# A change to a kernel

A Trainium2 kernel in Tile. Each change is traced through the code before it is run; then its result is given, and at the end why.

## The inputs

From the reference program:

~~~python
D_MODEL = 1024
BATCH = 1
SEQ = 256
DEPTH = 2
GRID_W = 64
CTX_LEN = 256
RWKV_HEAD = 64
RWKV_WIDTH = D_MODEL
RWKV_HEADS = RWKV_WIDTH // RWKV_HEAD
LORA_W = 64
LORA_A = 64
LORA_G = 160
GN_EPS = RWKV_HEAD * 1e-5
CONV_CH = D_MODEL
CONV_K = 31
PEER_HEADS = 8
PEER_NKEYS = 128
PEER_EXPERTS = PEER_NKEYS * PEER_NKEYS
PEER_QDIM = 256
PEER_HALF = PEER_QDIM // 2
PEER_TOPK = 16
PEER_CHUNK = 256
N_BRANCH = 2
NORM_EPS = 1e-6
LN_EPS = 1e-5
P_RWKV = 3 * RWKV_WIDTH + 2 * LORA_W + 2 * LORA_A + LORA_G
P_CONV = 2 * CONV_CH
P_GATE = N_BRANCH * D_MODEL
P_IN = P_RWKV + P_CONV + P_GATE
RWKV_SPLITS = (RWKV_WIDTH, 2 * RWKV_WIDTH, 3 * RWKV_WIDTH,
               3 * RWKV_WIDTH + LORA_W, 3 * RWKV_WIDTH + 2 * LORA_W,
               3 * RWKV_WIDTH + 2 * LORA_W + LORA_A, 3 * RWKV_WIDTH + 2 * LORA_W + 2 * LORA_A)
kernel_name = 'hybrid_rwkv7_conformer_peer_flow_block'
~~~

The reference program's inputs, by name, type and shape:

~~~text
x: float32 [1, 256, 1024]
c: float32 [1, 1024]
ctx: float32 [1, 256, 1024]
c_ctx: float32 [1024]
ada_w: float32 [2, 1024, 6144]
ada_b: float32 [2, 6144]
norm1_g: float32 [2, 1024]
norm2_g: float32 [2, 1024]
w_in: float32 [2, 1024, 7584]
shift_mu: float32 [2, 2, 3488]
w0: float32 [2, 2, 1024]
w2: float32 [2, 2, 64, 1024]
a0: float32 [2, 2, 1024]
a2: float32 [2, 2, 64, 1024]
g2: float32 [2, 160, 1024]
k_k: float32 [2, 1024]
k_a: float32 [2, 1024]
r_k: float32 [2, 16, 64]
lnx_g: float32 [2, 1024]
lnx_b: float32 [2, 1024]
w_oA: float32 [2, 1024, 1024]
conv_w: float32 [2, 31, 1024]
cnorm_g: float32 [2, 1024]
cnorm_b: float32 [2, 1024]
w_oB: float32 [2, 1024, 1024]
gate_b: float32 [2, 2048]
w_out: float32 [2, 1024, 1024]
w_q: float32 [2, 1024, 2048]
sub_keys: float32 [2, 8, 2, 128, 128]
peer_u: float32 [2, 16384, 1024]
peer_v: float32 [2, 16384, 1024]
final_g: float32 [1024]
~~~

## The kernel

This version passes the check below. Parts that the changes do not touch are left out, as marked.

~~~python
from contextlib import ExitStack
import numpy as np
import concourse.bass as bass
import concourse.tile as tile
from concourse import mybir
from concourse._compat import with_exitstack
F32 = mybir.dt.float32
FR = mybir.dt.float32r
U32 = mybir.dt.uint32
I32 = mybir.dt.int32
AF = mybir.ActivationFunctionType
OP = mybir.AluOpType
AX = mybir.AxisListType
PSUM = bass.MemoryType.PSUM
DRAM = bass.MemoryType.DRAM
P = 128
D = 1024
KT = 8
SEQ = 256
HEAD = 64
CH = 64
NKEY = 128
NH = 8
TOPK = 16
# ... lines 25 to 44 left out
def constants():
    c = np.zeros((P, NCST), np.float32)
    def put(name, a):
        o, n = CST[name]
        c[: a.shape[0], o:o + n] = a.reshape(a.shape[0], n)
    put("ident", np.eye(P, dtype=np.float32))
# ... lines 51 to 58 left out
    put("maskq", ((a < b) & (a // 16 == b // 16)).astype(np.float32))
    put("maskb", (a // 16 == np.arange(2)[None]).astype(np.float32))
    put("iota", np.tile(np.arange(P, dtype=np.float32), (P, 1)))
    put("rst", np.tile((np.arange(256) % CH != 0).astype(np.float32), (P, 1)))
    return c
# ... lines 64 to 71 stand in the diff
def body(ctx: ExitStack, tc: tile.TileContext, I, out):
    nc = tc.nc
    pe, act, dve, pool, sp = nc.tensor, nc.scalar, nc.vector, nc.gpsimd, nc.sync
    mm = pe.matmul
    const = ctx.enter_context(tc.tile_pool(name="const", bufs=1))
    wst = ctx.enter_context(tc.tile_pool(name="wst", bufs=2))
    dram = ctx.enter_context(tc.tile_pool(name="dram", bufs=1, space=DRAM))
# ... lines 79 to 82 left out
    ident, bdones, maskw, maska, maskd, maskq, maskb, iota, rst = (C(n) for n in (
        "ident", "bdones", "maskw", "maska", "maskd", "maskq", "maskb", "iota", "rst"))
    heads = (slice(0, 64), slice(64, 128))
# ... lines 86 to 92 left out
    def new_x(src, sl=slice(0, 512)):
# ... lines 94 to 101 left out
    def split(src, hi, lo, eng=None):
# ... lines 103 to 108 left out
    def split_w(src, n=P, pool_w=wst):
# ... lines 110 to 113 left out
    def load_w(src, pool_w=wst):
# ... lines 115 to 118 left out
        (wh, wl), (xh, xl) = w, x
# ... lines 120 to 129 left out
    def seqs(ap):
        return ap.rearrange("p (s t) -> p s t", t=SEQ)
# ... lines 132 to 149 left out
    def ada(l, nt, sil, pool_s, pool_w=wst, wtag="wraw", wbufs=2):
        _, V, mod, _ = LAYER[l]
        s0 = 0 if l == 0 or nt < 16 else 1
# ... lines 153 to 158 left out
    def mod_scale(l, i, ks=slice(0, KT)):
# ... lines 160 to 163 left out
        s0 = l * i
# ... lines 165 to 169 left out
        mm(ps, ones, sq, start=k == 0, stop=k == KT - 1)
# ... lines 171 to 174 left out
    for l in range(2):
        _, _, mod, AB = LAYER[l]
        both = l == 0
        full = slice(0, 512)
        lat = slice(256, 512)
        em = full if both else lat
        EN = em.stop - em.start
        def norm_mod(tmp, sl, which, hi, lo, before=lambda k: None):
# ... lines 183 to 185 left out
                t = tmp.tile([P, 512], F32, tag="nt", name="nt")
# ... lines 187 to 200 left out
        with tc.tile_pool(name="ps1", bufs=2, space=PSUM) as ps1, tc.tile_pool(name="t1", bufs=2) as t1:
            if l == 0:
# ... lines 203 to 221 left out
                sp.dma_start(LAYER[1][0], I["vec"][1, :, 0:56])
                ssq = ps1.tile([P, 512], F32, tag="mm", name="ssq")
                for k in range(KT):
                    sq = t1.tile([P, 512], F32, tag="sq", name="sq")
                    sum_sq(ssq, sq, k, full)
                norm_mod(t1, full, 0, hhi, hlo, before)
            else:
                norm_mod(t1, full, 0, hhi, hlo)
        vec = const.tile([P, NVEC], F32, tag="vec", name="vec")
        sp.dma_start(vec, I["vec"][l])
        V = vec_of(vec)
        c0 = const.tile([P, 28], F32, tag="c0", name="c0")
        dve.tensor_tensor(c0, V("mu0", 0, 28), V("mu1", 0, 28), op=OP.add)
        dve.tensor_scalar(c0, c0, -1.0, 1.0, op0=OP.mult, op1=OP.add)
        oka = const.tile([P, 8], F32, tag="oka", name="oka")
        dve.tensor_scalar(oka, V("k_a", 0, 8), -1.0, 1.0, op0=OP.mult, op1=OP.add)
        h = (hhi, hlo)
        if l:
            xsrc = dram.tile([P, KT, 512], F32, name="xd")
            sp.dma_start(xsrc[:, :, lat], X[:, :, lat])
        xs.close()
        with tc.tile_pool(name="psR", bufs=1, space=PSUM) as pr, tc.tile_pool(name="rw", bufs=1) as rw:
            Tn = rw.tile([P, 16, 16], F32, name="Tn")
# ... lines 245 to 251 stand in the diff
            def proj(nt, sl, tag="mm"):
                n = sl.stop - sl.start
                w = load_w(I["w_main"][l, nt])
                ps = pr.tile([P, 512], F32, tag=tag, name="pj", bufs=2)
                dense(ps[:, :n], wk(w), xk(h, sl))
                return ps
            def shift(ps, col, n, o, np_=P):
                act.activation(o[:np_, :n], ps[:np_, :n], AF.Copy, scale=c0[:np_, col:col + 1])
                os, pv = seqs(o[:np_, :n]), seqs(ps[:np_, :n])
                dve.scalar_tensor_tensor(os[:, :, 1:], pv[:, :, :SEQ - 1], V("mu0", col)[:np_], os[:, :, 1:],
                                         op0=OP.mult, op1=OP.add)
                dve.scalar_tensor_tensor(os[:, :, :SEQ - 1], pv[:, :, 1:], V("mu1", col)[:np_], os[:, :, :SEQ - 1],
# ... lines 264 to 275 stand in the diff
                return rw.tile([P, 512], F32, tag="tmp", name=name, bufs=6)
            wa = {}
            for nt, nm in ((24, "w"), (25, "a")):
                ps = proj(nt, full)
                z = tmp("z" + nm)
                shift(ps, nt, 512, z)
                if nm == "w":
                    act.activation(z, z, AF.Tanh)
                xs2 = [rw.tile([P, 512], FR, name=f"{nm}x{d}") for d in range(2)]
                for d, hs in enumerate(heads):
                    split(z[hs], xs2[d][hs], xs2[d][heads[1 - d]])
                wa[nm] = xs2
            def dense_g(nt, sl, out):
                return dense_w(load_w(I["w_main"][l, nt]), sl, out)
            def dense_w(w, sl, out, m=P, x=h):
                n = sl.stop - sl.start
                (wh, wl), (xh, xl) = wk(w, m), xk(x, sl)
                ps = pr.tile([P, 512], F32, tag="dn", name="dn", bufs=2)
                for k in range(KT):
# ... lines 295 to 301 stand in the diff
                padc = rw.tile([P, 286], F32, tag="padc", name="padc")
                acc = rw.tile([P, 512], F32, tag="tx", name="acc")
                ux = rw.tile([P, SEQ], F32, tag="ux", name="ux")
                sg = rw.tile([P, 512], F32, tag="to", name="csg")
                pp = []
                yield from dense_g(34 + j, em, pp)
                act.activation(sg[:, :EN], pp[0][:, :EN], AF.Sigmoid)
                yield
                yield from dense_g(26 + j, em, pp)
                p1 = pp[1]
                if both:
                    pool.memset(padc[:, 0:15], 0.0)
                    pool.memset(padc[:, 271:286], 0.0)
                    dve.tensor_tensor(padc[:, 15:271], p1[:, 0:256], sg[:, 0:256], op=OP.mult)
                dve.tensor_tensor(ux, p1[:, EN - 256:EN], sg[:, EN - 256:EN], op=OP.mult)
# ... lines 317 to 319 left out
            def conv_sum(j):
                padc, acc, ux = CV.pop(j)
                cw = lambda k: V("conv_w", j * 31 + k)
                dve.tensor_scalar(acc[:, 256:512], ux, cw(15), None, op0=OP.mult)
                for i, o in enumerate((-3, -2, -1, 1, 2, 3)):
# ... lines 325 to 329 left out
                if both:
                    dve.tensor_scalar(acc[:, 0:256], padc[:, 0:256], cw(0), None, op0=OP.mult)
                    for k in range(1, 31):
                        dve.scalar_tensor_tensor(acc[:, 0:256], padc[:, k:k + 256], cw(k), acc[:, 0:256],
                                                 op0=OP.mult, op1=OP.add)
# ... lines 335 to 338 left out
            def gate(i):
                ps = []
                yield from dense_g(42 + i, em, ps)
                o = rw.tile([P, 512], F32, tag="gt", name="gt")
# ... lines 343 to 345 left out
            def lora_g(i):
                n = (128, 32)[i]
                raw = wst.tile([P, KT, P], F32, tag="wraw", name="wraw", bufs=2)
                sp.dma_start(raw[:, :, :n], I["w_g1"][l, :, :, i * P:i * P + n])
                ps = []
                yield from dense_w(split_w(raw[:, :, :n], n), em, ps, n)
                o = rw.tile([P, 512], F32, tag="gt", name="gz")
                shift(ps[0], 26 + i, EN, o, n)
                act.activation(o[:n, :EN], o[:n, :EN], AF.Sigmoid)
                act.dma_start(g1d[:n, i, em], o[:n, :EN])
                yield
# ... lines 357 to 368 stand in the diff
                        if i == 0:
                            first = x
                        else:
                            dve.tensor_tensor(a[:, :, em], (first if i == 1 else a)[:, :, em], x[:, :, em], op=OP.add)
                            yield
                    dve.tensor_tensor(a[:, 0, em], a[:, 0, em], a[:, 1, em], op=OP.add)
                    ps = pr.tile([P, 512], F32, tag="dn", name="lnp", bufs=2)
                    mm(ps[:, :EN], ones, a[:, 0, em], start=True, stop=True)
                    out.append(ps)
                    yield
                ps = []
                yield from total(lambda i: cv[i], ps)
                mu = tmp("mu")
                act.activation(mu[:, em], ps[0][:, :EN], AF.Copy, scale=1.0 / D)
                yield
                for k in range(KT):
                    x = cv[k // 2][:, k % 2, em]
                    dve.tensor_tensor(x, x, mu[:, em], op=OP.subtract)
# ... lines 387 to 393 stand in the diff
                yield from total(square, ps)
                rs = tmp("rs")
                act.activation(rs[:, em], ps[1][:, :EN], AF.Sqrt, bias=eps[:, 2:3], scale=1.0 / D)
                dve.reciprocal(rs[:, em], rs[:, em])
                yield
# ... lines 399 to 404 left out
            def conv_split():
                cv = CV.pop("out")
                chi = hp.tile([P, KT, 512], FR, tag="hi", name="chi")
                clo = hp.tile([P, KT, 512], FR, tag="lo", name="clo")
                CV["hl"] = (chi, clo)
                for k in range(KT):
                    split(cv[k // 2][:, k % 2, em], chi[:, k, :EN], clo[:, k, :EN])
                    yield
            def yb(n):
                g = tmp("gy")
                sp.dma_start(g[:, :EN], gtd[:, 8 + n, em])
                ps = []
                yield from dense_w(load_w(I["w_oB"][l, n]), slice(0, EN), ps, x=CV["hl"])
                dve.tensor_tensor(g[:, :EN], g[:, :EN], ps[0][:, :EN], op=OP.mult)
                pool.dma_start(gtd[:, 8 + n, em], g[:, :EN])
                yield
            def g2_load():
                g = CV["g"] = []
# ... lines 423 to 429 stand in the diff
                    sp.dma_start(z[:n, :EN], g1d[:n, i, em])
                    gh, gl = (rw.tile([P, 512], FR, tag=x, name="g1" + x, bufs=2) for x in "kr")
                    split(z[:n, :EN], gh[:n, :EN], gl[:n, :EN])
                    g.append((n, wh, wl, gh, gl))
                    yield
            def gg(j):
                if j == 0:
                    CV["o"] = [hp.tile([P, KT, 512], FR, tag=x, name="o" + x) for x in ("hi", "lo")]
                og = tmp("og")
                sp.dma_start(og[:, :EN], ogd[:, j, em])
                ps = pr.tile([P, 512], F32, tag="dn", name="gp", bufs=2)
                js = slice(j * P, j * P + P)
                for i, (n, wh, wl, gh, gl) in enumerate(CV["g"]):
                    mm(ps[:, :EN], wh[:n, js], gh[:n, :EN], start=i == 0, stop=False)
                    mm(ps[:, :EN], wh[:n, js], gl[:n, :EN], start=False, stop=False)
                    mm(ps[:, :EN], wl[:n, js], gh[:n, :EN], start=False, stop=i == 1)
                    yield
                dve.tensor_tensor(og[:, :EN], og[:, :EN], ps[:, :EN], op=OP.mult)
                split(og[:, :EN], *(o[:, j, :EN] for o in CV["o"]))
                yield
            def ada_early():
# ... lines 451 to 457 stand in the diff
                    sp.dma_start(t, I["c"][s:s + 1].to_broadcast([P, D]))
                    act.activation(t, t, AF.Silu)
                    sil.append(t)
                yield
                for nt in range(16, 16 + ADA_EARLY):
                    ada(0, nt, sil, pl)
                    yield
# ... lines 465 to 471 stand in the diff
                    shift(ps[0], nt, sl.stop - sl.start, x[:, sl])
                    res.append(x)
                    yield
                PRJ[j] = res
            def lora(j, up):
                js = slice(j * P, j * P + P)
                for nm in ("w", "a"):
                    wr = rw.tile([P, 2, P], F32, tag="lw", name="lw", bufs=1)
                    for hs in heads:
                        pool.dma_start(wr[hs], I[nm + "2"][l, :, :, js])
                    wh = rw.tile([P, 2, P], FR, tag="lwh", name="lwh", bufs=1)
                    wl = rw.tile([P, P], FR, tag="lwl", name="lwl", bufs=1)
                    act.copy(wh, wr)
                    for d, hs in enumerate(heads):
                        dve.tensor_sub(wl[hs], wr[hs, d], f32(wh)[hs, d])
                    for d, hs in enumerate(heads):
                        x = wa[nm][d]
                        ps = pr.tile([P, 512], F32, tag="mm", name="up", bufs=2)
                        mm(ps, wh[:, d], x, start=True, stop=False)
                        mm(ps, wl[hs], x[hs], start=False, stop=True)
                        s = tmp("s" + nm)
                        act.activation(s, ps, AF.Sigmoid, bias=V(nm + "0" + "fb"[d], j))
                        up[nm, d] = s
                        yield W_LORA
            def head_rms(sq, n, epsv, name, tag, out):
                nb = n // P
                cp = pr.tile([P, 4, 2], F32, tag=tag, name=name + "c", bufs=2)
                for b in range(nb):
                    mm(cp[:, b], sq[:, b * P:b * P + P], bdones[:, 0:P:64], start=True, stop=True)
                rc = rw.tile([P, 4, 2], F32, tag="rc" + tag, name=name + "r", bufs=2)
                if epsv is None:
                    act.activation(rc[:, :nb], cp[:, :nb], AF.Sqrt)
                    dve.tensor_scalar(rc[:, :nb], rc[:, :nb], 1e-12, None, op0=OP.max)
                else:
                    act.activation(rc[:, :nb], cp[:, :nb], AF.Sqrt, bias=epsv, scale=1.0 / HEAD)
                dve.reciprocal(rc[:, :nb], rc[:, :nb])
                yield W_RMS
                bc = pr.tile([P, 512], F32, tag=tag, name=name + "b", bufs=2)
                for b in range(nb):
                    rb = rw.tile([P, 2, HEAD], F32, tag="rb" + tag, name=name + "x")
                    dve.tensor_copy(rb, rc[:, b].unsqueeze(2).to_broadcast([P, 2, HEAD]))
# ... lines 513 to 519 stand in the diff
                q = tmp("q")
                act.activation(q, k, AF.Square, scale=V("k_k", j))
                yield from lora(j, up)
                rn = []
                yield from head_rms(q, 512, None, "rn", "mm", rn)
# ... lines 525 to 531 stand in the diff
                def c4(x):
                    return x.rearrange("p s (c t) -> p s c t", t=CH)
                def c22(x):
                    return x.rearrange("p s (m q t) -> p s m q t", q=2, t=CH)
                for d in range(2):
                    sg, a = up["w", d], up["a", d]
                    E = rw.tile([P, 8, CH + 1], F32, tag="E", name="E")
                    pool.memset(E[:, :, 0:1], 1.0)
                    cs = tmp("cs")
                    for s in range(2):
                        ss = slice(s * 256, s * 256 + 256)
                        dve.tensor_tensor_scan(cs[:, ss], rst, sg[:, ss] if d == 0 else sg[:, ss][:, ::-1], 0.0,
                                               op0=OP.mult, op1=OP.add)
                    csv = cs.rearrange("p (c t) -> p c t", t=CH)
                    act.activation(E[:, :, 1:], csv, AF.Exp, scale=-DECAY)
                    em_ = cs
# ... lines 548 to 555 stand in the diff
                    kd = tmp("kd")
                    dve.tensor_scalar(kd, a, V("k_a", j), oka[:, j:j + 1], op0=OP.mult, op1=OP.add)
                    nb = a
                    dve.scalar_tensor_tensor(nb, kk, -1.0, a, op0=OP.mult, op1=OP.mult)
                    yield W_VEC
                    bkv = bk.rearrange("p (s m) q t -> p s m q t", s=2)
                    dve.tensor_tensor(bkv[:, :, :, 1:3], c22(dv(nb)), c22(seqs(em_)), op=OP.mult)
                    yield W_VEC
                    dve.tensor_tensor(cv(kr[:, :, 0]), c4(dv(kk)), cv(E[:, :, 0:CH]), op=OP.mult)
# ... lines 565 to 567 left out
                    cs0 = em.start // CH
                    dve.tensor_tensor(bkv[:, :, :, 0::3], c22(dv(kd)), c22(seqs(em_)), op=OP.mult)
                    yield W_VEC
                    dve.tensor_tensor(cv(kr[:, cs0:, 1]), c4(dv(r, em)), cv(E[:, cs0:, 1:]), op=OP.mult)
                    yield W_VEC
# ... lines 573 to 583 stand in the diff
                dve.scalar_tensor_tensor(ks[:, em], ks[:, em], V("r_k", j), r[:, em], op0=OP.mult, op1=OP.mult)
# ... lines 585 to 591 stand in the diff
                    return rw.tile([P, 16, n], F32, tag="q" + (tag or name), name=name)
                def pt(name):
                    return pr.tile([P, 16, 32], F32, tag="mm", name=name, bufs=2)
                quads = [slice(q, q + 32) for q in (0, 64, 32, 96)]
                lo_ = [slice(0, 32), slice(64, 96)]
                hi_ = [slice(32, 64), slice(96, 128)]
                bcast = lambda m: m[:, None, :].to_broadcast([P, 16, 32])
                pd = pt("pd")
                for d in range(2):
                    for c in range(8):
                        for b in range(2):
                            for hh, hs in enumerate(heads):
# ... lines 604 to 611 stand in the diff
                dve.transpose(XR, Dq.rearrange("p c (b s) -> p s b c", b=2))
                yield W_SMALL
                dve.tensor_tensor(Xs, XR[:, :, 0:16], XR[:, :, 16:32], op=OP.add)
                dve.tensor_tensor(Dg, pd, bcast(maskd), op=OP.mult)
                yield W_SMALL
                po_ = pt("po")
                for d in range(2):
                    for c in range(8):
                        for hh, hs in enumerate(heads):
                            mm(po_[lo_[hh], d * 8 + c], BK[d][hs, c // 2, 1 + c % 2, 0:32], KR[d][hs, c, 0, 32:64],
# ... lines 622 to 624 left out
                for x in lo_:
                    act.copy(Of[x], po_[x])
                ex = extra()
                prod = sq("prod", tag="Dq").rearrange("p a b -> p (a b)")
                for t in range(1, 16):
                    pv = prod[:, :t * t].rearrange("p (j i) -> p j i", j=t)
                    dve.tensor_tensor(pv, Xs[:, t, None, 0:t].to_broadcast([P, t, t]),
                                      Tn[:, 0:t, 0:t].rearrange("p i j -> p j i"), op=OP.mult)
                    dve.tensor_reduce(Tn[:, t, 0:t], pv, axis=AX.X, op=OP.add)
                    yield W_TRI
                Tx, Ty = sq("Tx", tag="XR"), sq("Ty", tag="Dq")
                for b in range(2):
                    bs = slice(16 * b, 16 * b + 16)
# ... lines 638 to 667 left out
                for u in range(16):
                    for hh in range(2):
                        mm(pq[hi_[hh], u], Of[lo_[hh], u], T32[lo_[hh], u], start=True, stop=True)
                    if u % MU == MU - 1:
                        yield W_MRG * MU / 2
                for x in hi_:
                    act.copy(PB[x], pq[x])
                yield W_SMALL
                for x in lo_:
                    act.copy(TT[x, :, 0:32], Td[x])
                yield W_SMALL
                pq = pt("m5")
                for u in range(16):
                    for hh in range(2):
                        mm(pq[lo_[hh], u], PB[hi_[hh], u], Td[hi_[hh], u], start=True, stop=True)
                    if u % MU == MU - 1:
                        yield W_MRG * MU / 2
                for x in lo_:
                    act.copy(TT[x, :, 32:64], pq[x])
                yield W_SMALL
                for x in hi_:
                    act.copy(TT[x, :, 32:64], Td[x])
                yield W_SMALL
# ... lines 691 to 811 stand in the diff
                dve.scalar_tensor_tensor(xc[:, em], mp_[:, :EN], -1.0 / HEAD, o[:, em], op0=OP.mult, op1=OP.add)
                sq = rw.tile([P, 512], F32, tag="to", name="osq")
                act.activation(sq[:, em], xc[:, em], AF.Square)
                yield
                rs = []
                yield from head_rms(sq[:, em], EN, eps[:, 1:2], "gn", "mm", rs)
                dve.tensor_tensor(xc[:, em], xc[:, em], rs[0], op=OP.mult)
                yield
                dve.tensor_scalar(xc[:, em], xc[:, em], V("lnx_g", j), V("lnx_b", j), op0=OP.mult, op1=OP.add)
                yield
                dve.tensor_tensor(xc[:, em], xc[:, em], bon[:, em], op=OP.add)
                pool.dma_start(ogd[:, j, em], xc[:, em])
                yield
            jobs = []
            def job(gen, t0, t1, n, *needs):
                jobs.append([t0, t1, n, gen, needs, 0])
                return len(jobs) - 1
            def step(i):
                t0, t1, n, gen, needs, k = jobs[i]
                for d in needs if k == 0 else ():
                    while jobs[d][3] is not None:
# ... lines 833 to 838 left out
            def due(i):
                t0, t1, n, gen, needs, k = jobs[i]
                return t0 + (t1 - t0) * min(1.0, k / n)
            NF = 4 * W_LORA + 2 * W_RMS + 15 * W_TRI + 15 * W_VEC + 12 * W_SMALL + 32 * W_MRG * 2 + 3.2
            pj, fj, cj = {}, {}, {}
# ... lines 844 to 847 left out
            job(conv_sum(0), 0, 0.5, 19, cv0)
# ... lines 849 to 853 left out
            t, gi, prev = 0.0, 0, None
            for a, j in order:
# ... lines 856 to 865 left out
                prev = job(g, t, t1, 8 * n, *([] if prev is None else [prev]))
                if a == "p":
                    pj[j] = prev
                elif a == "c":
                    lastc = job(conv_sum(j), t1, t1 + 0.5, 19, prev)
# ... lines 871 to 888 stand in the diff
                    break
                step(min(live, key=due))
        with tc.tile_pool(name="psO", bufs=1, space=PSUM) as po, tc.tile_pool(name="op", bufs=1) as op_:
            def t(name, bufs=2):
                return op_.tile([P, EN], F32, tag=name, name=name, bufs=bufs)
            loc = slice(0, EN)
            def ada_next(n):
                for _ in range(min(n * (1 - l), len(aq))):
                    ada(0, aq.pop(0), sil, op_, op_, "araw", 3)
            aq = list(range(16 + ADA_EARLY, 40))
            sil = ada_start(op_) if l == 0 else None
            ohi, olo = CV["o"]
            mhi = op_.tile([P, KT, EN], FR, name="mhi")
            mlo = op_.tile([P, KT, EN], FR, name="mlo")
            for n in range(8):
                ga, yb_ = t("ga"), t("yb")
                sp.dma_start(ga, gtd[:, n, em])
                sp.dma_start(yb_, gtd[:, 8 + n, em])
# ... lines 907 to 910 left out
                dve.tensor_tensor(ga, ga, yb_, op=OP.add)
# ... lines 912 to 917 left out
                ps = po.tile([P, 512], F32, tag="mm", name="ops", bufs=2)
# ... lines 919 to 931 left out
        TB = 32
# ... lines 933 to 935 left out
        with tc.tile_pool(name="psS", bufs=1, space=PSUM) as pps, tc.tile_pool(name="pw", bufs=1) as pw:
            hl = pw.tile([P, KT, 2, EN], FR, name="hl")
            class _TP:
                @staticmethod
                def tile(shape, dt, tag, name):
                    return pw.tile([P, EN], dt, tag="ge", name=name, bufs=4 if both else 6)
# ... lines 942 to 952 left out
            def times_h(ps, w, n):
                wh, wl = w
                for k in range(KT):
                    first, last = k == 0, k == KT - 1
# ... lines 957 to 1030 left out
            pp = Rt.enter_context(tc.tile_pool(name="psP", bufs=1, space=PSUM))
            pq = Rt.enter_context(tc.tile_pool(name="pq", bufs=1))
# ... lines 1033 to 1071 left out
            def route(tt):
# ... lines 1073 to 1108 left out
                wt = wG if own else pq.tile([P, NH, TOPK], F32, tag="wt", name="wt")
# ... lines 1110 to 1136 left out
            def gates(tb):
                Gs = pq.tile([P, P, TB], F32, tag="Gs", name="Gs", bufs=2)
                def build(t4):
                    t0 = tb * TB + t4 * 4
                    B = pq.tile([P, 4, P], F32, tag="ob", name="ob", bufs=2)
# ... lines 1142 to 1148 left out
                    A_ = pq.tile([P, 4, P], F32, tag="s", name="oa", bufs=2)
# ... lines 1150 to 1154 left out
                nb = build(0)
                for t4 in range(TB // 4):
                    A_, B = nb
                    if t4 + 1 < TB // 4:
                        nb = build(t4 + 1)
# ... lines 1160 to 1204 left out
            def vstage(e, first, last):
                (ah, al), (vh, vl) = A_of.pop(e), V_of.pop(e)
                for t in range(NDT):
                    ts = slice(t * P, t * P + P)
# ... lines 1209 to 1274 left out
    with tc.tile_pool(name="tf", bufs=2) as tf:
# ... lines 1276 to 1342 left out
~~~

## The check

Each version is built for the chip and then run in the instruction-level simulator with its race detector on. The run must end, and the outputs must be finite and agree with the reference within bounds. A version can fail by a data race, a semaphore race, a deadlock, NaN or inf, wrong values, a read of memory that it has not written, or a refusal by the build. The simulator fills memory that was never written with NaN and refuses most reads of bytes that still belong to an earlier tile. Tile gives a tile its slot at its first write; tiles of one tag take their slots in the order in which the code first writes them, while other ready work may be reordered; a deadlock over slots is found when the kernel is built.

## Change 1, to the kernel above

~~~diff
--- before.py
+++ after.py
@@ -64,8 +64,10 @@
 W_VEC, W_SMALL, W_LORA, W_RMS, W_TRI, W_MRG = 0.3, 0.15, 0.5, 0.5, 1.2, 0.11
 FRONT, LEAD, DENSE = 0.94, 1.0, 7.5
 LN0, LN1, OUT0, OUT1 = 7.0, 7.5, 7.6, 8.3
-MU = 4
+MU = 16
+KY = 4
 ADA_PE = 8
+KRB, BKB = 3, 4
 ADA_EARLY = 8
 GATHER = (128, 0)
 @with_exitstack
@@ -245,7 +247,7 @@
             pool.memset(Tn, 0.0)
             pool.memset(Tn.rearrange("p a b -> p (a b)")[:, 0:256:17], 1.0)
             TTs = []
-            for i in range(3):
+            for i in range(2):
                 tt = rw.tile([P, 16, 64], F32, name=f"TT{i}")
                 pool.memset(tt, 0.0)
                 TTs.append(tt)
@@ -264,12 +266,12 @@
                                          op0=OP.mult, op1=OP.add)
             VS = []
             for i in range(4):
-                vt = rw.tile([P, 2, P], F32, name=f"VS{i}")
+                vt = rw.tile([P, 2, 2, P], F32, name=f"VS{i}")
                 pool.memset(vt, 0.0)
                 VS.append(vt)
             WT = []
             for i in range(2):
-                wt = rw.tile([P, 2, 2, 2, 64], F32, name=f"WT{i}")
+                wt = rw.tile([P, 2, 4, 2, 64], F32, name=f"WT{i}")
                 pool.memset(wt, 0.0)
                 WT.append(wt)
             def tmp(name, n=512):
@@ -295,7 +297,7 @@
                     mm(ps[:m, :n], wh(k), xh(k), start=k == 0, stop=False)
                     mm(ps[:m, :n], wh(k), xl(k), start=False, stop=False)
                     mm(ps[:m, :n], wl(k), xh(k), start=False, stop=k == KT - 1)
-                    if k < KT - 1:
+                    if k % KY == KY - 1 and k < KT - 1:
                         yield
                 out.append(ps)
             def conv(j):
@@ -357,12 +359,12 @@
             def conv_ln():
                 cv = []
                 for i in range(4):
-                    c_ = rw.tile([P, 8, 2, CH], F32, tag="KR", name="cln", bufs=6).rearrange("p a b t -> p (a b t)")
+                    c_ = rw.tile([P, 8, 2, CH], F32, tag=("KR", "BK")[i == 3], name="cln", bufs=(KRB, BKB)[i == 3]).rearrange("p a b t -> p (a b t)")
                     cv.append(c_.rearrange("p (k t) -> p k t", k=2))
                     pool.dma_start(cv[i][:, :, em], cvd[:, 2 * i:2 * i + 2, em])
                 yield
                 def total(parts, out):
-                    a = rw.tile([P, 8, 2, CH], F32, tag="BK", name="cls", bufs=6).rearrange("p a b t -> p (a b t)")
+                    a = rw.tile([P, 8, 2, CH], F32, tag="BK", name="cls", bufs=BKB).rearrange("p a b t -> p (a b t)")
                     a = a.rearrange("p (k t) -> p k t", k=2)
                     for i in range(4):
                         x = parts(i)
@@ -387,7 +389,7 @@
                     if k % 2:
                         yield
                 def square(i):
-                    q = rw.tile([P, 8, 2, CH], F32, tag="BK", name="clq", bufs=6).rearrange("p a b t -> p (a b t)")
+                    q = rw.tile([P, 8, 2, CH], F32, tag="BK", name="clq", bufs=BKB).rearrange("p a b t -> p (a b t)")
                     q = q.rearrange("p (k t) -> p k t", k=2)
                     act.activation(q[:, :, em], cv[i][:, :, em], AF.Square)
                     return q
@@ -423,7 +425,7 @@
                 for i, (r0, n) in enumerate(((0, 128), (128, 32))):
                     raw = wst.tile([P, KT, P], F32, tag="wraw", name="g2r", bufs=2).rearrange("p k n -> p (k n)")
                     sp.dma_start(raw[:n], I["g2"][l, r0:r0 + n])
-                    wh, wl = (rw.tile([P, D], FR, tag="BK", name="g2" + x, bufs=6) for x in "hl")
+                    wh, wl = (rw.tile([P, D], FR, tag="BK", name="g2" + x, bufs=BKB) for x in "hl")
                     split(raw[:n], wh[:n], wl[:n])
                     yield
                     z = tmp("z")
@@ -451,7 +453,7 @@
                 class pl:
                     @staticmethod
                     def tile(shape, dt, tag, name):
-                        return rw.tile(shape, dt, tag="KR", name=name, bufs=6)
+                        return rw.tile(shape, dt, tag="KR", name=name, bufs=KRB)
                 sil = []
                 for s in range(2):
                     t = pl.tile([P, D], F32, "KR", "sil")
@@ -465,7 +467,7 @@
             PRJ = {}
             def project(j):
                 res = []
-                for nm, nt, sl, nb in (("k", 8 + j, full, 2), ("r", j, em, 2), ("v", 16 + j, full, 3)):
+                for nm, nt, sl, nb in (("k", 8 + j, full, 2), ("r", j, em, 2), ("v", 16 + j, full, 2)):
                     x = rw.tile([P, 512], F32, tag=nm, name=nm, bufs=nb)
                     ps = []
                     yield from dense_g(nt, sl, ps)
@@ -513,7 +515,25 @@
                     mm(bc[:, b * P:b * P + P], rb.rearrange("p h t -> p (h t)"), ident, start=True, stop=True)
                 yield W_RMS
                 out.append(bc[:, :n])
-            RDY = {}
+            EE = {}
+            SPL = []
+            for g in range(4):
+                SPL.append({n: dram.tile([8, P, 2, 2, w], F32, tag=f"{n}d{g}", name=n + "d") for n, w in
+                            (("kr", 128), ("bk", 128), ("bt", 128), ("tt", 64))})
+                SPL[g]["vt"] = dram.tile([4, P, 2, 2, P], F32, tag=f"vtd{g}", name="vtd")
+            bond = dram.tile([8, P, 512], F32, tag="bond", name="bond")
+            def spill(nm, j, d, src):
+                pool.dma_start(SPL[j // 2][nm][:, :, j % 2, d].rearrange("c q n -> q c n"), src)
+            def turn_over(nm, j, d, srcs):
+                for i in range(0, len(srcs), 4):
+                    n = min(4, len(srcs) - i)
+                    tr = pr.tile([P, 4, P], F32, tag="mm", name="tr", bufs=2)
+                    for m in range(n):
+                        pe.transpose(tr[:, m], srcs[i + m], ident)
+                    t = rw.tile([P, 4, P], F32, tag="bt", name="bt", bufs=2)
+                    act.copy(t[:, :n], tr[:, :n])
+                    pool.dma_start(SPL[j // 2][nm][i:i + n, :, j % 2, d].rearrange("c q n -> q c n"), t[:, :n])
+                    yield W_SMALL
             def front(j):
                 k, r, v = PRJ.pop(j)
                 up = {}
@@ -525,7 +545,9 @@
                 kk = tmp("kk")
                 dve.scalar_tensor_tensor(kk, k, V("k_k", j), rn[0], op0=OP.mult, op1=OP.mult)
                 yield W_VEC
-                ee = rw.tile([P, 2, 8], F32, tag="ee", name="ee", bufs=3)
+                if j % 2 == 0:
+                    EE[j // 2] = rw.tile([P, 2, 2, 8], F32, tag="ee", name="ee", bufs=3)
+                ee = EE[j // 2][:, j % 2]
                 KR, BK, kds = [], [], []
                 def cv(ap):
                     return ap.rearrange("p (s c) t -> p s c t", c=4)
@@ -548,8 +570,8 @@
                     act.activation(em_, cs, AF.Exp, scale=DECAY)
                     act.copy(ee[:, d], E[:, :, CH])
                     yield W_VEC
-                    kr = rw.tile([P, 8, 2, CH], F32, tag="KR", name="KR", bufs=6)
-                    bk = rw.tile([P, 4, 4, CH], F32, tag="BK", name="BK", bufs=6)
+                    kr = rw.tile([P, 8, 2, CH], F32, tag="KR", name="KR", bufs=KRB)
+                    bk = rw.tile([P, 4, 4, CH], F32, tag="BK", name="BK", bufs=BKB)
                     def dv(ap, sl=full):
                         x = seqs(ap[:, sl])
                         return x if d == 0 else x[:, :, ::-1]
@@ -573,11 +595,24 @@
                     KR.append(kr)
                     BK.append(bk)
                     kds.append(kd)
-                TT = TTs[j % 3]
-                bon = rw.tile([P, 512], F32, tag="bon", name="bon", bufs=2)
-                RDY[j] = (KR, BK, v, ee, bon, TT)
-                yield from solve(KR, BK, TT, lambda: bonus(j, kds, r, v, bon))
-            def bonus(j, kds, r, v, bon):
+                    if both:
+                        spill("kr", j, d, kr.rearrange("p c i t -> p c (i t)"))
+                    else:
+                        pool.dma_start(SPL[j // 2]["kr"][4:, :, j % 2, d].rearrange("c q n -> q c n"),
+                                       kr[:, 4:].rearrange("p c i t -> p c (i t)"))
+                        pool.dma_start(SPL[j // 2]["kr"][:4, :, j % 2, d, 0:64].rearrange("c q n -> q c n"), kr[:, :4, 0])
+                    b8 = bk.rearrange("p m (i q) t -> p (m i) (q t)", i=2)
+                    spill("bk", j, d, b8)
+                    yield from turn_over("bt", j, d, [b8[:, c] for c in range(7)])
+                vr = rw.tile([P, 512], F32, tag="vr", name="vr", bufs=1)
+                act.copy(seqs(vr), seqs(v)[:, :, ::-1])
+                for d, x in enumerate((v, vr)):
+                    yield from turn_over("vt", j, d, [x[:, i * P:i * P + P] for i in range(4)])
+                TT = TTs[j % 2]
+                yield from solve(KR, BK, TT, lambda: bonus(j, kds, r, v))
+                for d in range(2):
+                    spill("tt", j, d, TT[:, d * 8:d * 8 + 8])
+            def bonus(j, kds, r, v):
                 ks = kds[0]
                 dve.tensor_tensor(ks[:, em], kds[0][:, em], kds[1][:, em], op=OP.add)
                 yield W_VEC
@@ -585,7 +620,9 @@
                 yield W_VEC
                 bp = pr.tile([P, 512], F32, tag="mm", name="bp", bufs=2)
                 mm(bp[:, :EN], bdones, ks[:, em], start=True, stop=True)
+                bon = tmp("bon")
                 dve.tensor_tensor(bon[:, em], bp[:, :EN], v[:, em], op=OP.mult)
+                pool.dma_start(bond[j, :, em], bon[:, em])
                 yield W_VEC
             def solve(KR, BK, TT, extra):
                 def sq(name, n=32, tag=None):
@@ -604,8 +641,8 @@
                                 q, cs = hh * 64 + 32 * b, slice(32 * b, 32 * b + 32)
                                 mm(pd[q:q + 32, d * 8 + c], BK[d][hs, c // 2, 1 + c % 2, cs], KR[d][hs, c, 0, cs],
                                    start=True, stop=True)
-                        if c % 2 == 1:
-                            yield 0.25
+                        if c % 4 == 3:
+                            yield 0.5
                 Dq, Dg, Of = sq("Dq"), sq("Dg"), sq("Of")
                 dve.tensor_tensor(Dq, pd, bcast(maskq), op=OP.mult)
                 XR, Xs = sq("XR"), sq("Xs", 16)
@@ -691,121 +728,131 @@
                 next(ex)
                 yield W_SMALL
             OY = {}
-            def chain(j):
-                KR, BK, v, ee, bon, TT = RDY.pop(j)
-                vr = rw.tile([P, 512], F32, tag="vr", name="vr", bufs=1)
-                act.copy(seqs(vr), seqs(v)[:, :, ::-1])
-                vd = (v, vr)
-                oY = rw.tile([P, 512], F32, tag="oY", name="oY", bufs=2)
-                OY[j] = (oY, bon)
-                dh = [(d, hs) for d in range(2) for hs in heads]
+            def chain(g):
+                pairs = range(2)
+                ee = EE.pop(g)
+                oY = rw.tile([P, 2, 512], F32, tag="oY", name="oY", bufs=1)
+                for p in pairs:
+                    OY[2 * g + p] = oY[:, p]
                 mw3 = maskw.rearrange("p (i t) -> p i t", t=64)
                 em_at = lambda c: both or c >= 4
-                def wprod(c, h, wps):
+                pd = [(p, d) for p in pairs for d in range(2)]
+                KR, BK, BT, TT = {}, {}, {}, {}
+                def load(c):
+                    sl = SPL[g]
+                    kr = KR[c] = rw.tile([P, 2, 2, 2, 64], F32, tag="ckr", name="ckr", bufs=3)
+                    if em_at(c):
+                        sp.dma_start(kr.rearrange("q p d i t -> q p d (i t)"), sl["kr"][c])
+                    else:
+                        sp.dma_start(kr[:, :, :, 0], sl["kr"][c, :, :, :, 0:64])
+                    BK[c] = rw.tile([P, 2, 2, P], F32, tag="cbk", name="cbk", bufs=2)
+                    sp.dma_start(BK[c], sl["bk"][c])
+                    x = heads[c % 2]
+                    sp.dma_start(VS[c % 4][x], sl["vt"][c // 2, x])
+                    TT[c] = rw.tile([P, 2, 2, 64], F32, tag="ctt", name="ctt", bufs=2)
+                    sp.dma_start(TT[c], sl["tt"][c])
+                    if c < 7:
+                        BT[c] = rw.tile([P, 2, 2, P], F32, tag="BV", name="BV", bufs=2)
+                        sp.dma_start(BT[c], sl["bt"][c])
+                def wprod(c, h):
                     hs, half = heads[h], heads[c % 2]
-                    wp = wps[h] = pr.tile([P, 2, 2, 2, 64], F32, tag=f"wp{h}", name="wp")[:, 0]
-                    for d in range(2):
-                        bk = BK[d][hs, c // 2].rearrange("p q t -> p (q t)")
+                    wp = pr.tile([P, 2, 2, 2, 64], F32, tag=f"wp{h}", name="wp")
+                    for p, d in pd:
+                        bk = BK[c][hs, p, d]
                         if em_at(c):
-                            mm(wp[:, d], bk[:, c % 2 * P:c % 2 * P + P], KR[d][hs, c], start=True, stop=True)
+                            mm(wp[:, p, d], bk, KR[c][hs, p, d], start=True, stop=True)
                         else:
-                            mm(wp[half, d, 0], bk[:, c % 2 * 192:c % 2 * 192 + 64], KR[d][hs, c, 0], start=True, stop=True)
-                def wmask(c, h, wps):
+                            mm(wp[half, p, d, 0], bk[:, c % 2 * 64:c % 2 * 64 + 64], KR[c][hs, p, d, 0],
+                               start=True, stop=True)
+                    return wp.rearrange("q p d i t -> q (p d) i t")
+                def wmask(c, h, wp):
                     W = WT[c % 2]
                     m = mw3[:, 0:2] if c % 2 == 0 else mw3[:, 2:0:-1]
-                    wp = wps[h]
                     if em_at(c):
-                        dve.tensor_tensor(W[:, h], wp, m[:, None].to_broadcast([P, 2, 2, 64]), op=OP.mult)
+                        dve.tensor_tensor(W[:, h], wp, m[:, None].to_broadcast([P, 4, 2, 64]), op=OP.mult)
                     else:
                         x = heads[c % 2]
-                        dve.tensor_tensor(W[x, h, :, 0], wp[x, :, 0], m[x, None, 0].to_broadcast([64, 2, 64]), op=OP.mult)
-                BVs = {}
-                def trans(c):
-                    for i in range(2 - c % 2):
-                        BVs[c + i, 0] = VS[(c + i) % 4]
-                    tr = pr.tile([P, 4, P], F32, tag="tr", name="tr")
-                    for d in range(2):
-                        bk = BK[d][:, c // 2].rearrange("p q t -> p (q t)")
-                        if c < 7:
-                            pe.transpose(tr[:, d], bk[:, c % 2 * P:c % 2 * P + P], ident)
-                        if c % 2 == 0:
-                            pe.transpose(tr[:, 2 + d], vd[d][:, c * CH:c * CH + P], ident)
-                    if c % 2 == 0:
-                        for i, ts in enumerate(heads):
-                            act.copy(BVs[c + i, 0][ts], tr[ts, 2:4])
-                    if c < 7:
-                        BVs[c, 1] = rw.tile([P, 2, P], F32, tag="BV", name="BV", bufs=2)
-                        act.copy(BVs[c, 1], tr[:, 0:2])
-                wps = {}
+                        dve.tensor_tensor(W[x, h, :, 0], wp[x, :, 0], m[x, None, 0].to_broadcast([64, 4, 64]), op=OP.mult)
+                def times_w(o, c, i, alone):
+                    for n, (p, d) in enumerate(pd):
+                        for h, hs in enumerate(heads):
+                            l_, r_ = WT[c % 2][:, h, p * 2 + d, i], VS[c % 4][:, p, d, hs]
+                            if i:
+                                l_, r_ = r_, l_
+                            mm(o[hs, p, d], l_, r_, start=n == 0, stop=alone and n == 3)
+                def times_s(o, c, i, S):
+                    for n, (p, d) in enumerate(pd):
+                        for hs in heads:
+                            l_, r_ = KR[c][hs, p, d, i], S[hs, p, d]
+                            if i:
+                                l_, r_ = r_, l_
+                            mm(o[hs, p, d], l_, r_, start=False, stop=n == 3)
+                load(0)
                 for h in range(2):
-                    wprod(0, h, wps)
-                    wmask(0, h, wps)
-                trans(0)
-                yield
-                S = None
-                for c in range(8):
-                    last = c == 7
-                    VSc, BKc = BVs.pop((c, 0)), BVs.pop((c, 1), None)
-                    W, sah = WT[c % 2], heads[1 - c % 2]
-                    p1 = pr.tile([P, 4, 2, 64], F32, tag="p1", name="p1")
+                    wmask(0, h, wprod(0, h))
+                load(1)
+                yield
+                S = {0: None}
+                for c in range(9):
+                    yc = c - 1 if c and em_at(c - 1) else None
+                    last = c >= 7
+                    if c < 8:
+                        bs = pr.tile([P, 2, 2, 2, 64], F32, tag="p1", name="p1")
+                        times_w(bs[:, 0], c, 0, S[c] is None)
+                    sy = pr.tile([P, 2, 2, 2, 64], F32, tag="p2", name="p2")
+                    if yc is not None:
+                        y = sy[:, 1]
+                        times_w(y, yc, 1, S[yc] is None)
+                    if c < 8 and S[c] is not None:
+                        times_s(bs[:, 0], c, 0, S[c])
+                    if yc is not None and S[yc] is not None:
+                        times_s(y, yc, 1, S[yc])
+                    if c < 8:
+                        B = rw.tile([P, 2, 2, 64], F32, tag="B", name="B", bufs=2)
+                        act.copy(B, bs[:, 0])
                     if not last:
-                        wn = {}
-                        wprod(c + 1, 0, wn)
-                    for d in range(2):
-                        for h, hs in enumerate(heads):
-                            mm(p1[hs, 0, d], W[:, h, d, 0], VSc[:, d, hs], start=True, stop=S is None)
-                        if S is not None:
-                            for hs in heads:
-                                mm(p1[hs, 0, d], KR[d][hs, c, 0], S[hs, d], start=False, stop=True)
-                    B = rw.tile([P, 2, 64], F32, tag="B", name="B", bufs=2)
-                    act.copy(B, p1[:, 0])
+                        wp = wprod(c + 1, 0)
+                    if yc is not None:
+                        s0, t0 = yc // 4 * SEQ, yc % 4 * CH
+                        for d, ov in ((0, oY[:, :, s0 + t0:s0 + t0 + CH]),
+                                      (1, oY[:, :, s0 + SEQ - CH - t0:s0 + SEQ - t0][:, :, ::-1])):
+                            if yc % 4 < 2:
+                                dve.tensor_copy(ov, y[:, :, d])
+                            else:
+                                dve.tensor_tensor(ov, ov, y[:, :, d], op=OP.add)
                     if not last:
-                        wmask(c + 1, 0, wn)
-                        wprod(c + 1, 1, wn)
+                        wmask(c + 1, 0, wp)
+                    if c < 6:
+                        load(c + 2)
                     yield
-                    for d, hs in dh:
-                        mm(p1[hs, 1, d], TT[hs, d * 8 + c], B[hs, d], start=True, stop=True)
+                    if c == 8:
+                        break
+                    sa = sy[:, 0]
+                    for p, d in pd:
+                        for hs in heads:
+                            mm(sa[hs, p, d], TT[c][hs, p, d], B[hs, p, d], start=True, stop=True)
+                    if not last:
+                        wp = wprod(c + 1, 1)
                     for h, hs in enumerate(heads):
-                        (dve.tensor_copy if h else act.copy)(VSc[sah, :, hs], p1[hs, 1])
+                        (dve.tensor_copy if h else act.copy)(VS[c % 4][heads[1 - c % 2], :, :, hs], sa[hs])
                     if not last:
-                        wmask(c + 1, 1, wn)
-                        if c % 2 == 0:
-                            trans(c + 1)
+                        wmask(c + 1, 1, wp)
                     yield
                     if not last:
-                        st = p1[:, 3]
-                        for d in range(2):
+                        for p, d in pd:
                             for hs in heads:
-                                mm(st[hs, d], BKc[:, d, hs], VSc[:, d, hs], start=True, stop=True)
-                        Sn = rw.tile([P, 2, 64], F32, tag="S", name="S", bufs=3)
-                        if S is not None:
-                            dve.tensor_tensor(Sn, st, S, op=OP.add)
-                        dve.tensor_tensor(Sn, st if S is None else Sn,
-                                          ee[:, :, c].unsqueeze(2).to_broadcast([P, 2, 64]), op=OP.mult)
-                        if c % 2:
-                            trans(c + 1)
+                                mm(bs[hs, 1, p, d], BT[c][:, p, d, hs], VS[c % 4][:, p, d, hs], start=True, stop=True)
+                        Sn = rw.tile([P, 2, 2, 64], F32, tag="S", name="S", bufs=3)
+                        if S[c] is not None:
+                            dve.tensor_tensor(Sn, bs[:, 1], S[c], op=OP.add)
+                        dve.tensor_tensor(Sn, bs[:, 1] if S[c] is None else Sn,
+                                          ee[:, :, :, c].unsqueeze(3).to_broadcast([P, 2, 2, 64]), op=OP.mult)
+                        S[c + 1] = Sn
                         yield
-                    if em_at(c):
-                        y = p1[:, 2]
-                        for d in range(2):
-                            if S is not None:
-                                for hs in heads:
-                                    mm(y[hs, d], S[hs, d], KR[d][hs, c, 1], start=True, stop=False)
-                            for h, hs in enumerate(heads):
-                                mm(y[hs, d], VSc[:, d, hs], W[:, h, d, 1], start=S is None, stop=True)
-                        s0, t0 = c // 4 * SEQ, c % 4 * CH
-                        for d, ov in ((0, oY[:, s0 + t0:s0 + t0 + CH]),
-                                      (1, oY[:, s0 + SEQ - CH - t0:s0 + SEQ - t0][:, ::-1])):
-                            if c % 4 < 2:
-                                act.copy(ov, y[:, d])
-                            else:
-                                dve.tensor_tensor(ov, ov, y[:, d], op=OP.add)
-                        yield
-                    if not last:
-                        S = Sn
             def tail(j):
-                oY, bon = OY.pop(j)
-                o = oY
+                o = OY.pop(j)
+                bon = tmp("bl")
+                sp.dma_start(bon[:, em], bond[j, :, em])
                 mp_ = pr.tile([P, 512], F32, tag="mm", name="mu", bufs=2)
                 mm(mp_[:, :EN], bdones, o[:, em], start=True, stop=True)
                 xc = rw.tile([P, 512], F32, tag="tx", name="xc")
@@ -871,18 +918,19 @@
                 t = t1
             for j in range(1, 8):
                 fj[j] = job(front(j), FRONT * (j - 1), FRONT * j, NF, pj[j], fj[j - 1])
-            for j in range(8):
-                cj[j] = job(chain(j), j, j + 1, 32 if both else 28, fj[j], *([cj[j - 1]] if j else []))
-                tl = job(tail(j), j + 1, j + 1.35, 6, cj[j], *([tl] if j else []))
+            for g in range(4):
+                cj[g] = job(chain(g), 2 * g + 1, 2 * g + 3, 25, fj[2 * g], fj[2 * g + 1], *([cj[g - 1]] if g else []))
+                for j in (2 * g, 2 * g + 1):
+                    tl = job(tail(j), 2 * g + 3, 2 * g + 3.35, 6, cj[g], *([tl] if j else []))
             cl = job(conv_ln(), LN0, LN1, 20, lastc)
-            cs = job(conv_split(), LN1, LN1 + 0.1, 8, cl, prev)
+            cs = cs_ = job(conv_split(), LN1, LN1 + 0.1, 8, cl, prev)
             for n in range(8):
                 cs = job(yb(n), OUT0 + n * (OUT1 - OUT0) / 8, OUT0 + (n + 1) * (OUT1 - OUT0) / 8, 8, cs)
-            gl_ = job(g2_load(), OUT0, OUT0 + 0.2, 4, cl)
+            gl_ = job(g2_load(), OUT0, OUT0 + 0.2, 4, cs_)
             for j in range(8):
                 cs = job(gg(j), OUT1 + j * 0.02, OUT1 + j * 0.02 + 0.02, 3, cs, gl_, tl)
             if both:
-                job(ada_early(), OUT0, OUT1, 1 + ADA_EARLY, cl)
+                job(ada_early(), OUT0, OUT1, 1 + ADA_EARLY, cs_)
             while True:
                 live = [i for i in range(len(jobs)) if jobs[i][3] is not None]
                 if not live:
~~~

### Trace

1. The hunks, in order.
 - Constants: `MU` goes from 4 to 16; `KY`, `KRB=3`, `BKB=4` are new.
 - `TTs` shrinks from 3 to 2. `VS` becomes [P,2,2,128], `WT` [P,2,4,2,64].
 - `dense_w` yields only at k=3.
 - `conv_ln`, `g2_load` and `ada_early` take tags KR/BK with 3/4 slots; `v` has 2.
 - New DRAM tiles `SPL`, `bond`; new `spill`, `turn_over` (PSUM tag "mm", SBUF tag "bt").
 - `front` spills kr, bk, bt, vt, tt; `EE` is shared by a pair; `bonus` writes `bond`.
 - `chain(g)` handles two j at once, with PSUM tags wp0, wp1, p1, p2 and SBUF tags ckr, cbk, ctt, BV, B, S, oY.
 - `tail` reloads the bonus through `tmp("bl")`.
 - Job list: 4 chains; `g2_load` and `ada_early` wait for `cs_`.

2. Space. PSUM before: mm 2, dn 2, wp0, wp1, tr, p1 = 8 banks. After: mm 2, dn 2, wp0, wp1, p1, p2 = 8. Each new PSUM tile is 512 fp32, one bank. SBUF gains in KiB: VS 4, WT 4, B 1, S 1.5, BV 2, ckr 6, cbk 4, ctt 2, bt 4, ee about 0.2: 28.7. Losses: TT 4, KR 12, BK 8, v 2, bon 4: 30. oY and vr keep their totals. The pool does not grow.

3. Do spilled bytes match what the chain reads? `b8` folds q pairs: an even c gives [kd, nb], an odd c [nb, kd], 128 columns. The old code took `c % 2 * P`, the same bytes. The narrow branch took column 0 or 192; within one chunk that is 0 or 64, as `bk[:, c % 2 * 64:...]` has it. `vt` holds four 128-column blocks; `VS[c % 4][x]` takes `sl["vt"][c // 2, x]` with x = heads[c % 2], the half that the old `tr[ts, 2:4]` copy filled. Layout agrees.

4. Is DRAM read that was never written? For l=1 the kr columns 64:128 of chunks 0–3 are not spilled; `load` then reads only `0:64`, and `wprod`/`times_s` use only index 0 there. y begins at yc=4, whose kr is whole. `bt` chunk 7 is neither written (`range(7)`) nor read (`if c < 7`). `tt` is spilled after `solve`, and the chain needs `fj[2 * g]` and `fj[2 * g + 1]`. Every read has an earlier write.

5. PSUM flags of `bs[:, 0]`. `times_w` starts only at n == 0, once for each hs. The Trainium skill's PSUM page says that a start clears the bits of the whole bank on the quadrants written, so n=1..3 overwrite their own columns and `times_s` with start=False adds. The heads use partitions 0–63 and 64–127, so neither clears the other's. Between `times_w` and `times_s` only y matmuls run, in the p2 bank. `bs[:, 1]` starts again in the p1 bank later, but it needs VS, hence sa, hence B, which has already read `bs[:, 0]`; data survives a bit clear.

6. The p2 bank: y is `sy[:, 1]`, sa is `sy[:, 0]`. Could sa's starts clear y's bits mid-group? Both y parts are emitted before sa. sa needs B, produced from `bs` after `times_s(bs...)`; y's operands, `S[yc]`, `KR[yc]`, `VS[yc % 4]` and `WT[yc % 2]`, are older than that. y is complete on the printed order. DVE reads of y and the sa writes share a bank; Tile's bank tracking orders them.

7. Trips. c=0: S[0] is None, `alone` true, no y; sa; S[1] = bs*ee. c=1: bs with S[1], y of 0 alone. c=4: S[4] for bs, yc=3. c=7: no wprod, no load, no S; c=8: y of 7 with S[7], then break. Yields: 1 + 7*3 + 2 + 1 = 25, as the job states. `WT[yc % 2]` is read by y at the top of iteration c, before `wmask(c + 1)` rewrites that same tile. Closed by program order.

8. Slots in the chain. ckr: at `load(c + 2)`, c-1 was last read by y above, so c, c+1, c+2 fit 3. cbk: c is finished, so c+1, c+2 fit 2. ctt: TT[c] is still to be read by sa, so the new DMA waits for sa(c); BV likewise waits for the S update. Does sa(c) or S(c+1) need anything after those DMAs on the SP queue? They need TT[c], BT[c], VS[c] and B, all loaded at least one iteration before. The wait ends, no cycle. S: c-1, c, c+1 in 3 slots.

9. oY has one slot. chain(g+1)'s first y copy waits for tail(2g+1). The tail needs chain(g), bond and tags mm, tx, to, rc, rb and tmp, none held by chain(g+1). It proceeds.

10. `tmp` has 6 slots and the tail now holds one. Suspicion: bl taken while a front has four sigmoid tiles and kk would block cs, while a front `tr` precedes the tail's "mm" tiles, closing a cycle. NF = 37.54. Tails of g=0 start at 3.0, when front(4) (2.82 to 3.76) stands at about 7.2. Lora, rms and kk sum to 3.3; each d pass is 2.4, so d=1 took its cs near 5.7. Live then at most kd0, a1, kk, cs, kd1, plus bl: 6. At 5.0 front(6) is near 12, in `solve`, with two kd tiles. At 7.0 fronts are over (6.58). The cycle does not form.

11. KR and BK. `conv_ln` starts at 7.0, after the fronts: 3 KR plus one BK. In the square pass BK holds cln3, q0, q1, a: exactly 4; q0 and q1 are freed by the first add, before q2. `g2_load` takes 4 BK, now after `conv_split` released cln3. `ada_early` has two sil tiles and one further KR slot; the inside of `ada` is left out, so nothing rests on it.

12. Others. `v` lives as long as `r`, up to `bonus`, and r already had 2. EE has 3 slots: front(6) waits for chain(0), due at 3. `TTs[j % 2]` waits for the tt spill, tracked. MU=16 over 16 u yields once. DVE operands: the mask broadcast is [4,2,64], and ee collapses to [4,64], legal patterns with one PSUM input. bonus keeps three yields, and its DMA precedes the last. oY: yc%4 of 0 and 1 copy blocks 0,3 and 1,2; 2 and 3 add to them.

13. No fault follows from the printed lines. The riskiest new access is the shared-bank accumulation of `times_w`/`times_s`, closed by `start=n==0` per head with the other group in p2; next is `tmp("bl")`, closed by the job times. The forecast is that the check passes.

Verdict before the run: it passes the check (chance of passing: 75 in 100).

### Result

The version passed the check.

## Why change 1 passed

A near version failed with a data race:

~~~text
PsumBankConflict: PSUM bank conflict (core 0): PE WRITE(wp_2372) and the earlier PE WRITE(wp_2372) both use PSUM bank 4, partitions 0-31, and nothing orders them: the earlier instruction is PE instruction #1057 and engine PE is only synchronized with PE instructions through #933. PSUM collision: two Tensor Engine matmuls from different row tiles (stationary operands at SBUF partitions 0 and 64, tiling mode 64x128) write the same PSUM bank quadrant (partitions 0-127 and 0-127) without ordering. The PE array runs different row tiles of one tiling mode concurrently; on trn2 this is NRT error 1004 (PSUM_COLLISION) at 4 or more fp32 columns per matmul and silently wrong sums at 1-2 columns.
[cut]
~~~

From that version to this one (the hunks that bear on the fault; 3 others are left out):

~~~diff
--- before.py
+++ after.py
@@ -755,28 +755,27 @@
                         BT[c] = rw.tile([P, 2, 2, P], F32, tag="BV", name="BV", bufs=2)
                         sp.dma_start(BT[c], sl["bt"][c])
-                def wprod(c, p):
-                    half = heads[c % 2]
-                    wp = pr.tile([P, 4, 2, 64], F32, tag="wp", name="wp")
-                    for h, hs in enumerate(heads):
-                        for d in range(2):
-                            bk = BK[c][hs, p, d]
-                            if em_at(c):
-                                mm(wp[:, h * 2 + d], bk, KR[c][hs, p, d], start=True, stop=True)
-                            else:
-                                mm(wp[half, h * 2 + d, 0], bk[:, c % 2 * 64:c % 2 * 64 + 64], KR[c][hs, p, d, 0],
-                                   start=True, stop=True)
-                    return wp
-                def wmask(c, p, wp):
+                def wprod(c, h):
+                    hs, half = heads[h], heads[c % 2]
+                    wp = pr.tile([P, 2, 2, 2, 64], F32, tag=f"wp{h}", name="wp")
+                    for p, d in pd:
+                        bk = BK[c][hs, p, d]
+                        if em_at(c):
+                            mm(wp[:, p, d], bk, KR[c][hs, p, d], start=True, stop=True)
+                        else:
+                            mm(wp[half, p, d, 0], bk[:, c % 2 * 64:c % 2 * 64 + 64], KR[c][hs, p, d, 0],
+                               start=True, stop=True)
+                    return wp.rearrange("q p d i t -> q (p d) i t")
+                def wmask(c, h, wp):
                     W = WT[c % 2]
                     m = mw3[:, 0:2] if c % 2 == 0 else mw3[:, 2:0:-1]
                     if em_at(c):
-                        dve.tensor_tensor(W[:, p], wp, m[:, None].to_broadcast([P, 4, 2, 64]), op=OP.mult)
+                        dve.tensor_tensor(W[:, h], wp, m[:, None].to_broadcast([P, 4, 2, 64]), op=OP.mult)
                     else:
                         x = heads[c % 2]
-                        dve.tensor_tensor(W[x, p, :, 0], wp[x, :, 0], m[x, None, 0].to_broadcast([64, 4, 64]), op=OP.mult)
+                        dve.tensor_tensor(W[x, h, :, 0], wp[x, :, 0], m[x, None, 0].to_broadcast([64, 4, 64]), op=OP.mult)
                 def times_w(o, c, i, alone):
                     for n, (p, d) in enumerate(pd):
                         for h, hs in enumerate(heads):
-                            l_, r_ = WT[c % 2][:, p, h * 2 + d, i], VS[c % 4][:, p, d, hs]
+                            l_, r_ = WT[c % 2][:, h, p * 2 + d, i], VS[c % 4][:, p, d, hs]
                             if i:
                                 l_, r_ = r_, l_
@@ -790,6 +789,6 @@
                             mm(o[hs, p, d], l_, r_, start=False, stop=n == 3)
                 load(0)
-                for p in pairs:
-                    wmask(0, p, wprod(0, p))
+                for h in range(2):
+                    wmask(0, h, wprod(0, h))
                 load(1)
                 yield
@@ -812,5 +812,5 @@
                         act.copy(B, bs[:, 0])
                     if not last:
-                        wmask(c + 1, 0, wprod(c + 1, 0))
+                        wp = wprod(c + 1, 0)
                     if yc is not None:
                         s0, t0 = yc // 4 * SEQ, yc % 4 * CH
~~~

The place most easily broken is the product `mm(wp[:, p, d], bk, KR[c][hs, p, d], ...)`. The stationary operand starts at SBUF partition 0 or 64 with the head, while the output covers all 128 partitions. The rule, stated by the message and by the Trainium skill's PSUM page, is that matmuls from different row tiles of one tiling mode must not write one bank quadrant unordered, because the PE may run them concurrently. Queue order is not enough.

The near version's `wprod(c, p)` looped over both heads into one `wp` bank, as `wp[:, h * 2 + d]`. The message names `wp_2372` twice, stationary partitions 0 and 64, mode 64x128, and PE synchronized only through #933 while the earlier write is #1057. Partitions 0 and 64 are where `BK[c][hs, p, d]` starts for the two heads, so the pair is an h=0 and an h=1 matmul of one such tile.

Here `wprod(c, h)` takes `tag=f"wp{h}"`, so one tile holds both pairs p and both d of a single head: one row tile per bank. The kernel before the change also had one `wp{h}` tile per head.

The chain's other half-height products, `mm(o[hs, p, d], l_, r_, ...)` in `times_s` and `mm(sa[hs, p, d], TT[c][hs, p, d], ...)`, write the quadrants of their own head, so row tiles 0 and 64 stay in separate quadrants.

On a chip. No chip run of this version is shown, and a pass in the simulator leaves that open.

The trace in hindsight. The forecast was right. One detail of step 8 is false: it counts B among what was loaded at least one iteration before, but `act.copy(B, bs[:, 0])` makes B in the same iteration. That copy does not go through the SP queue, so the step's conclusion stands. The deciding place was not examined, however: step 2 counts wp0 and wp1 only as banks, and steps 5 and 6 ask about start flags and accumulation order, not about which row tile writes which bank. Step 5's remark that the heads use partitions 0–63 and 64–127 also covers the row tiles of `times_s`, but it was used for flags only, and `wprod` writes all 128 partitions. Step 13 therefore ranked the wrong access as riskiest.

Step 10 rests partly on left-out lines of `front` and of `step`, and on planned job times; step 11's reading of `ada` is left out, as it says. The pass settles for the checker the doubts over `tmp`, `oY` and BK slots.

To carry over. When matmuls that contract over half the partitions are regrouped into shared PSUM tiles, check for each bank quadrant that all its unordered writers of one tiling mode have stationary operands starting at the same partition; one tile per row tile, or outputs in separate quadrants, keeps it safe.
